# A change to a kernel

A Trainium2 kernel in raw Bass. Each change is traced through the code before it is run; then its result is given, and at the end why.

## The inputs

From the reference program:

~~~python
D_MODEL = 1024
BATCH = 1
SEQ = 256
DEPTH = 2
D_MIX = D_MODEL
POOL_WIDTH = D_MIX // 4
POOL_WINDOWS = (2, 4, 8, 16)
POOL_GROUP_DIM = POOL_WIDTH // len(POOL_WINDOWS)
NSA_WIDTH = D_MIX - POOL_WIDTH
N_Q_HEADS = 8
HEAD_DIM = NSA_WIDTH // N_Q_HEADS
N_KV_GROUPS = 2
HEADS_PER_GROUP = N_Q_HEADS // N_KV_GROUPS
KV_WIDTH = N_KV_GROUPS * HEAD_DIM
N_BRANCHES = 3
CMP_STRIDE = 16
CMP_BLOCK = 2 * CMP_STRIDE
SLC_BLOCK = 64
N_SELECT = 16
WINDOW = 512
Q_BLOCK = 128
D_FF = 2816
D_IN = POOL_WIDTH + NSA_WIDTH + 6 * KV_WIDTH + N_BRANCHES * N_Q_HEADS
ALPHA = (2.0 * DEPTH) ** 0.25
BETA = (8.0 * DEPTH) ** -0.25
LN_EPS = 1e-5
NEG_BIG = -1e30
SEL_BIG = 1e30
GRID_W = 64
CTX_LEN = 256
HEAD_DIM_2 = 64
A_Q_HEADS = 8
A_KV_HEADS = 2
B_HEADS = 4
B_KEY_DIM = 128
B_VAL_DIM = 128
HGRN_CHUNK = 32
C_HEADS = 16
NA_ROWS = 8
NA_COLS = 16
CONV_W = 3
ROPE_THETA = 10000.0
EPS = 1e-6
ATTN_SCALE = HEAD_DIM_2 ** -0.5
HGRN_SCALE = B_KEY_DIM ** -0.5
N_EVEN = (DEPTH + 1) // 2
def setup_inputs(seed=0):
    out = dict(first_inputs(seed))
    for name, value in second_inputs(seed + 1).items():
        if name != "x":
            out[name + "_2"] = value
    return out
def setup_inputs(seed=0):
    import zlib
    import numpy as np
    out = dict(_drawn_inputs(seed))
    spreads = {}
    factors = {'pool_scale': 8.0,
     'cmp_pos_k': 57.01,
     'cmp_pos_v': 8.0,
     'even_q_norm_2': 6.966,
     'even_k_norm_2': 8.0,
     'odd_rpb_2': 8.0,
     'ffn_conv_b_2': 4.206}
    for name, (base, spread) in spreads.items():
        noise = np.random.default_rng([zlib.crc32(name.encode()), seed]).standard_normal(out[name].shape)
        drawn = base * np.exp(spread * noise) if base else spread * noise
        out[name] = jnp.asarray(drawn.astype(out[name].dtype))
    for name, factor in factors.items():
        out[name] = (out[name] * factor).astype(out[name].dtype)
    return out
~~~

## The kernel

This version passes the check below. Parts that the changes do not touch are left out, as marked.

~~~python
from contextlib import ExitStack, contextmanager
import numpy as np
import concourse.bass as bass
from concourse import mybir
class Buffers:
    pass
class Conv:
    def __init__(self, tap, bias):
        self.tap, self.bias = tap, bias
F32 = mybir.dt.float32
F32R = mybir.dt.float32r
ALU = mybir.AluOpType
# ... lines 13 to 15 left out
P = 128
D = 1024
FT = D // P
S = 256
# ... lines 20 to 31 left out
HD = 96
NH = 8
NG = 2
HPG = NH // NG
KVW = NG * HD
STRIDE = 16
CBLK = 32
NC = S // STRIDE - 1
# ... lines 40 to 63 left out
PAR_TILES = 7
# ... lines 65 to 152 left out
    def __init__(self, eng, sem, base=0):
        self.eng, self.sem, self.base, self.n = eng, sem, base, 0
# ... lines 155 to 159 left out
    for dst, src in ahead:
# ... lines 161 to 192 left out
def ln_scalar(act, k, s, t, par_g, par_b):
# ... lines 194 to 196 left out
    def second_half(tt):
        act.wait_ge(s["ln_shift"], tt + 1)
        act.activation(t.z[:, tt, BANK:D], k.ps[:, 2 * tt + 1, :], ACT.Identity, bias=t.shift[:, tt:tt + 1],
                       scale=t.rstd[:, tt:tt + 1]).then_inc(s["z1_ready"], 1)
# ... lines 201 to 206 left out
def turned(k, f, bank=4):
# ... lines 208 to 216 left out
def ln_buffers(nc, ctx):
    def sb(name, shape):
        return ctx.enter_context(nc.sbuf_tensor(f"{name}_{nc.next_id()}", shape, F32))
# ... lines 220 to 228 left out
def post_scalar(act, k, s, t, st=0):
    if st == 0:
        act.activation(t.shift[:, 0:1], k.eps[:, 1:2], ACT.Sqrt)
    for tt in range(TT):
        made, at = st * TT + tt + 1, 4 * st + 2 * tt
# ... lines 234 to 241 left out
def post_scale(dve, k, s, t, st=0):
    for tt in range(TT):
        made, at = st * TT + tt + 1, 4 * st + 2 * tt
# ... lines 245 to 268 left out
class Norm:
# ... lines 270 to 275 left out
    def scale(self, f, st):
# ... lines 277 to 304 left out
    def spread(self, pe, s):
# ... lines 306 to 339 left out
class Begin:
# ... lines 341 to 347 left out
    def __init__(self, nc, ctx, k, w):
        self.k, self.w = k, w
        self.rows = ctx.enter_context(nc.sbuf_tensor("par_rows", [P, PAR_TILES, P], F32))
# ... lines 351 to 360 left out
    def load_vectors(self, act, s):
        w, rows = self.w, self.rows
        act.wait_ge(s["rows_zeroed"], 1)
        act.activation(self.warm[96:P, :], rows[96:P, 2, 0:1], ACT.Copy)
        for name, tile, r in self.VECTORS:
            a = w[name]
            src = a.rearrange("(r p) -> r p", p=P) if len(a.shape) == 1 else a.rearrange("l (r p) -> (l r) p", p=P)
            act.dma_start(rows[r:r + src.shape[0], tile, :], src).then_inc(s["rows_in"], 16)
    def load_rest(self, sp, s):
        w, rows = self.w, self.rows
        for dst, src in self.consts:
# ... lines 372 to 392 left out
    def turn_x(self, pe, s):
# ... lines 394 to 396 left out
        for f in range(FT):
            for tt in range(TT):
                at = f % 2 * S + tt * P
# ... lines 400 to 408 left out
    def turn_rest(self, pe, s, step):
# ... lines 410 to 415 left out
        if step in (2, 3):
# ... lines 417 to 421 left out
            for i in range(FT // 2):
                f = (step - 2) * (FT // 2) + i
                for tt in range(TT):
                    at = i % 2 * S + tt * P
# ... lines 426 to 450 left out
def ffn_phase(nc, k, w_gate, w_up, w_down, src, ln=None, conv=None, post=None, mod=None, loaded=None, ahead=(), reloads=False, begin=None, norm=None):
# ... lines 452 to 460 left out
    with ExitStack() as ctx:
        def sb(name, shape, dt=F32):
            return ctx.enter_context(nc.sbuf_tensor(f"{name}_{nc.next_id()}", shape, dt))
# ... lines 464 to 485 left out
        with phase(nc, names) as (block, s):
# ... lines 487 to 620 left out
            def _(act):
# ... lines 622 to 630 left out
                def step(t, n, fixed):
# ... lines 632 to 641 left out
                    else:
                        for a in range(2):
                            act.wait_ge(s["c_ready"], t * 2 + (a + 1))
                            act.activation(cv[n][:, a, :], c[n][:, a, :], ACT.Identity, bias=conv.bias(t, a),
                                           scale=conv.tap(1, t, a)).then_inc(s["mid_ready"], 1)
# ... lines 647 to 697 left out
            def _(dve):
# ... lines 699 to 708 left out
                def step(t, n, fixed):
# ... lines 710 to 719 left out
                    if conv is not None:
# ... lines 721 to 725 left out
                        for a in range(2):
                            dve.wait_ge(s["mid_step"], t * 4 + (a + 1))
                            dve.scalar_tensor_tensor(cv[n][:, a, 0:S - 1], c[n][:, a, 1:S], conv.tap(2, t, a),
                                                     cv[n][:, a, 0:S - 1], ALU.mult, ALU.add).then_inc(s["mid_step"], 1)
# ... lines 730 to 741 left out
                    dve.tensor_tensor(h_lo[n][:, :], hid[n][:, :], h_hi[n][:, :].bitcast(F32), ALU.subtract).then_inc(s["h_ready"], 1)
# ... lines 743 to 758 left out
                for f in range(FT if not norm else 0):
                    if begin:
                        dve.wait_ge(s["x_used"], f // 2 + 1)
                    dve.tensor_copy(x_hi[:, f, :], src(f)).then_inc(s["x_hi"], 1)
# ... lines 763 to 778 left out
def ffn_both_phase(nc, k, b, w_gate, w_up, w_down, conv, gains, loaded, ahead, l):
# ... lines 780 to 786 left out
    T = S + CTX
    with ExitStack() as ctx:
        def sb(name, shape, dt=F32):
            return ctx.enter_context(nc.sbuf_tensor(f"{name}_{nc.next_id()}", shape, dt))
# ... lines 791 to 807 left out
        with phase(nc, names) as (block, s):
# ... lines 809 to 847 left out
            def _(pe):
# ... lines 849 to 855 left out
                def first_gate_up():
                    for f in range(FT):
                        pe.wait_ge(s["x_hi"], f + 1)
                        for n in range(2):
                            for a in range(2):
                                if f == 0:
                                    pe.wait_ge(s["w_hi"], 2 * n + a + 1)
# ... lines 863 to 925 left out
            def _(act):
                def hi_gu(t, n, a, fixed):
                    if a == 0:
                        act.wait_ge(gu_in[n], 16 * (fixed - n) + 32 if fixed is not None else (t - n) * 16 + 32)
                    act.activation(gu_hi[n][:, a, :, :], wgu[n][:, a, :, :], ACT.Copy).then_inc(s["w_hi"], 1)
                def hi_dn(t, n, fixed):
                    act.wait_ge(dn_in[n], 8 * (fixed - n) + 16 if fixed is not None else (t - n) * 8 + 16)
                    act.activation(dn_hi[n][:, :], wdn[n][:, :], ACT.Copy).then_inc(s["w_hi"], 1)
# ... lines 934 to 941 left out
                def step(t, n, fixed):
# ... lines 943 to 945 left out
                    for a in range(2):
                        act.activation(cv[n][:, a, :, :].rearrange("p s t -> p (s t)"), gu(n, a), ACT.Identity, bias=conv.bias(t, a),
                                       scale=conv.tap(1, t, a)).then_inc(s["mid_ready"], 1)
# ... lines 949 to 975 left out
            def _(dve):
                def lo_gu(n, a, made, first=False):
                    dve.wait_ge(s["w_hi"], made)
# ... lines 979 to 983 left out
                def lo_dn(n, made):
                    dve.wait_ge(s["w_hi"], made)
                    dve.tensor_tensor(dn_lo[n][:, :], wdn[n][:, :], dn_hi[n][:, :].bitcast(F32), ALU.subtract).then_inc(s["dn_split"], 1)
                def lo_pair(i):
# ... lines 988 to 992 left out
                    dve.tensor_tensor(ch_lo[n][:, :, :], ctx_hid[:, 2 * i:2 * i + 2, :], ch_hi[n][:, :, :].bitcast(F32),
                                      ALU.subtract).then_inc(s["pair_lo"], 1)
                def step(t, n, fixed):
# ... lines 996 to 999 left out
                    for a in range(2):
                        dve.scalar_tensor_tensor(cv[n][:, a, :, 1:S], streams(n, a)[:, :, 0:S - 1], conv.tap(0, t, a),
                                                 cv[n][:, a, :, 1:S], ALU.mult, ALU.add).then_inc(s["mid_step"], 1)
                    for a in range(2):
                        dve.wait_ge(s["mid_step"], t * 4 + (a + 1))
                        dve.scalar_tensor_tensor(cv[n][:, a, :, 0:S - 1], streams(n, a)[:, :, 1:S], conv.tap(2, t, a),
                                                 cv[n][:, a, :, 0:S - 1], ALU.mult, ALU.add).then_inc(s["mid_step"], 1)
# ... lines 1007 to 1015 left out
                    dve.tensor_tensor(h_lo[n][:, :], hid[n][:, :], h_hi[n][:, :].bitcast(F32), ALU.subtract).then_inc(s["h_ready"], 1)
# ... lines 1017 to 1037 left out
def out_phase(nc, k, chunks, ln=None, post=None, ahead=(), stream=None, raw=None):
    names = ["w0_in", "w1_in", "w2_in", "hi_made", "lo_made", "chunk_done", "ahead_in"] + (LN_SEMS if ln else POST_SEMS)
    LAST = len(chunks) - 1
    SLOTS = 3
    with ExitStack() as ctx:
        def sb(name, shape):
            return ctx.enter_context(nc.sbuf_tensor(f"{name}_{nc.next_id()}", shape, F32R))
        w_hi, w_lo = sb("out_w_hi", [P, SLOTS, D]), sb("out_w_lo", [P, SLOTS, D])
        y_hi, y_lo = sb("out_y_hi", [P, SLOTS, S]), sb("out_y_lo", [P, SLOTS, S])
        t = ln_buffers(nc, ctx)
        if stream is not None:
            chunks = [(y, raw[:, n % SLOTS, :]) for n, y in enumerate(chunks)]
        with phase(nc, names) as (block, s):
# ... lines 1051 to 1060 left out
            def _(pe):
# ... lines 1062 to 1066 left out
                for n, (y, _) in enumerate(chunks):
                    rows, m = y.shape[0], n % SLOTS
                    if n == 0:
                        for p, (a, b) in enumerate(((y_hi, w_hi), (y_hi, w_lo), (y_lo, w_hi))):
                            pe.wait_ge(s["lo_made"] if p else s["hi_made"], p or 2)
                            for tt in range(TT):
                                for c in range(2):
                                    last = pe.matmul(k.ps[:, 2 * tt + c, :], a[0:rows, m, tt * P:(tt + 1) * P], b[0:rows, m, c * BANK:(c + 1) * BANK],
# ... lines 1075 to 1078 left out
                    for tt in range(TT):
                        for c in range(2):
                            for p, (a, b) in enumerate(((y_hi, w_hi), (y_hi, w_lo), (y_lo, w_hi))):
                                last = pe.matmul(k.ps[:, 2 * tt + c, :], a[0:rows, m, tt * P:(tt + 1) * P], b[0:rows, m, c * BANK:(c + 1) * BANK],
# ... lines 1083 to 1089 left out
            def _(act):
                for n, (y, moving) in enumerate(chunks):
                    rows, m = y.shape[0], n % SLOTS
# ... lines 1093 to 1096 left out
                    act.activation(w_hi[0:rows, m, :], moving, ACT.Copy).then_inc(s["hi_made"], 1)
                    act.activation(y_hi[0:rows, m, :], y, ACT.Copy).then_inc(s["hi_made"], 1)
# ... lines 1099 to 1103 left out
            def _(dve):
                for n, (y, moving) in enumerate(chunks):
                    rows, m = y.shape[0], n % SLOTS
                    dve.wait_ge(s["hi_made"], 2 * n + 1)
                    dve.tensor_tensor(w_lo[0:rows, m, :], moving, w_hi[0:rows, m, :].bitcast(F32), ALU.subtract).then_inc(s["lo_made"], 1)
                    dve.wait_ge(s["hi_made"], 2 * n + 2)
                    dve.tensor_tensor(y_lo[0:rows, m, :], y, y_hi[0:rows, m, :].bitcast(F32), ALU.subtract).then_inc(s["lo_made"], 1)
# ... lines 1111 to 1113 left out
                    post_vector(dve, k, s, t, *post)
def mixer1_columns():
    tok = [(U0, U0 + 256, 0), (VS0, VS0 + KVW, 256), (VW0, D_IN, 256 + KVW)]
    keys = [(KC0, KC0 + 2 * KVW, 0), (KS0, KS0 + KVW, 2 * KVW), (KW0, KW0 + KVW, 3 * KVW)]
# ... lines 1118 to 1124 stand in the diff
    names = ["x_hi", "piece_hi", "piece_lo", "w_in", "pool_in", "cmp_in", "pos_in", "tok_done", "tok_used", "feat_done", "feat_used", "q_done", "q_used",
             "pos_turned", "pos_ready", "blocks_ready", "taps_done", "taps_kept", "hid_done", "hid_ready", "rep_zeroed", "rep_ready", "v_done", "cmp_done", "band_done", "band_used",
             "mix_done", "gate_ready"]
    with ExitStack() as ctx:
        def sb(name, shape, dt=F32):
# ... lines 1130 to 1136 stand in the diff
        pos_rows = sb("pos_rows", [CBLK, 2, HD])
        pos = sb("pos_T", [HD, 2, CBLK])
        flat = sb("cmp_blocks", [HD, 2 * CBLK * NG * NC + TAP_COLS - NG * NC])
        blocks = flat[:, 0:2 * CBLK * NG * NC].rearrange("d (n c g b) -> d n c g b", n=2, c=CBLK, g=NG)
        part = sb("cmp_parts", [P, 2, HD])
        hidden = sb("cmp_hidden", [HD, 2, NG, NC])
        rep = sb("cmp_hidden_v", [HD, NG, HPG, 32])
        pool_w = sb("pool_w_b", [P, 2, POOL_C])
        band = spare[:, CBLK * HD:CBLK * HD + TT * len(POOL_WINDOWS) * S].rearrange("p (a g t) -> p a g t", a=TT, t=S)
# ... lines 1146 to 1155 stand in the diff
                    sp.dma_start(pos_rows[:, n, :], w[f"cmp_pos_{kv}"][l]).then_inc(s["pos_in"], 16)
                for dst, src in column_loads(w_q, w["w_in"].rearrange("l (f p) n -> l p f n", p=P)[l], mixer1_columns()[2]):
                    sp.dma_start(dst, src).then_inc(s["w_in"], 16)
                w1_in = [w[f"cmp_{kv}_w1"].rearrange("l (c d) j -> l d c j", d=HD)[l] for kv in "kv"]
                sp.dma_start(w1[0][:, :, :], w1_in[0]).then_inc(s["cmp_in"], 16)
                for n, kv in enumerate("kv"):
                    sp.dma_start(w2[:, n, :], w[f"cmp_{kv}_w2"][l]).then_inc(s["cmp_in"], 16)
                pw = w["pool_w"].rearrange("l (a b) c d -> l b c a d", b=2)
                for b in range(2):
                    sp.dma_start(pool_w[64 * b:64 * b + 64, :, :], pw[l, b]).then_inc(s["pool_in"], 16)
                sp.wait_ge(s["tok_done"], TT)
                sp.dma_start(band, w["c_band"]).then_inc(s["pool_in"], 16)
# ... lines 1168 to 1177 stand in the diff
                    for bank, col, n in ((tt, 0, 256 + KVW), (2 + tt, 256 + KVW, KVW + 3 * NH)):
                        for f in range(FT):
                            last = pe.matmul(k.ps[:, bank, 0:n], k.x_T[:, f, tt * P:(tt + 1) * P], m.w_tok[:, f, col:col + n],
                                             start=(f == 0), stop=(f == FT - 1), skip_group_check=True)
                    last = pe.matmul(k.ps[:, 2 + tt, KVW:KVW + 3 * NH], k.one_row[0:1, :], k.b_gate[0:1, :], start=False,
                                     stop=True, skip_group_check=True)
                    last.then_inc(s["tok_done"], 1)
                pe.wait_ge(s["pos_in"], 32)
# ... lines 1186 to 1207 stand in the diff
                        last = pe.matmul(k.ps[64 * (g % 2):64 * (g % 2) + 64, 2 + g // 2, 0:S], u_tok[:, tt, g * POOL_C:(g + 1) * POOL_C],
# ... lines 1209 to 1215 stand in the diff
                        at, j = (n * CBLK + c) * NG * NC, c % TAP_ROWS
                        last = pe.matmul(k.ps[j * TAP_COLS:(j + 1) * TAP_COLS, 4 + n, 0:HD], flat[:, at:at + TAP_COLS], w1[n][:, c, :],
                                         start=(c < TAP_ROWS), stop=(c >= CBLK - TAP_ROWS), skip_group_check=True)
                    last.then_inc(s["taps_done"], 1)
                pe.wait_ge(s["band_used"], 2)
                for g in range(4):
                    r = 64 * (g % 2)
# ... lines 1223 to 1234 stand in the diff
                                     skip_group_check=True)
                last.then_inc(s["v_done"], 1)
                pe.wait_ge(s["hid_ready"], 2)
                pe.matmul(k.ps[0:HD, 6, 0:NG * NC], w2[:, 0, :], hidden[:, 0, :, :].rearrange("d g b -> d (g b)"), start=True,
                          stop=True).then_inc(s["cmp_done"], 1)
            @block.gpsimd
            def _(pool):
                pool.memset(rep[:, :, :, :], 0.0).then_inc(s["rep_zeroed"], 1)
                pool.memset(m.kc_T[:, :, :], 0.0).then_inc(s["rep_zeroed"], 1)
                pool.memset(flat[:, 2 * CBLK * NG * NC:2 * CBLK * NG * NC + TAP_COLS - NG * NC], 0.0).then_inc(s["rep_zeroed"], 1)
            @block.scalar
            def _(act):
# ... lines 1247 to 1253 stand in the diff
                    hi(i)
                for tt in range(TT):
                    act.wait_ge(s["tok_done"], tt + 1)
# ... lines 1257 to 1270 stand in the diff
                        hi(i)
                    kept(i - 2)
                act.wait_ge(s["band_done"], 1)
                for a in range(2):
                    act.activation(pooled[:, a, :], k.ps[:, 2 + a, 0:S], ACT.Copy).then_inc(s["band_used"], 1)
                for n in (1, 0):
                    act.wait_ge(s["hid_done"], 2 - n)
                    act.activation(hidden[:, n, :, :].rearrange("d g b -> d (g b)"), k.ps[0:HD, n, 0:NG * NC], ACT.Gelu_apprx_tanh).then_inc(s["hid_ready"], 1)
                act.wait_ge(s["cmp_done"], 1)
                act.wait_ge(s["rep_zeroed"], 3)
                act.activation(m.kc_T[:, :, 0:NC], k.ps[0:HD, 6, 0:NG * NC].rearrange("d (g b) -> d g b", g=NG), ACT.Copy)
# ... lines 1282 to 1289 stand in the diff
                for i in range(2):
                    lo(i)
                dve.wait_ge(s["pos_turned"], 1)
                dve.tensor_copy(pos[:, :, :].rearrange("d n c -> d (n c)"), k.ps[0:HD, 7, 0:2 * CBLK]).then_inc(s["pos_ready"], 1)
                for tt in range(TT):
                    dve.wait_ge(s["tok_done"], tt + 1)
                    dve.tensor_copy(u_tok[:, tt, :], k.ps[:, tt, 0:256])
                    dve.tensor_copy(m.v_slc[:, tt, :], k.ps[:, tt, 256:256 + KVW]).then_inc(s["tok_used"], 2)
                    dve.wait_ge(s["gate_ready"], tt + 1)
# ... lines 1299 to 1315 stand in the diff
                    dve.tensor_copy(part[:, n, :], k.ps[:, 4 + n, 0:HD]).then_inc(s["taps_kept"], 1)
                dve.wait_ge(s["rep_zeroed"], 3)
                dve.wait_ge(s["hid_ready"], 1)
                dve.tensor_copy(rep[:, :, :, 0:NC], hidden[:, 1, :, :].unsqueeze(2).broadcast_to([HD, NG, HPG, NC])).then_inc(s["rep_ready"], 1)
# ... lines 1320 to 1323 left out
                for g in range(NG):
                    dve.tensor_tensor(m.v_blk[:, g, :, :], k.ps[:, 7, g * HD:(g + 1) * HD].unsqueeze(1).broadcast_to([P, HPG, HD]),
                                      k.unit[:, :].unsqueeze(2).broadcast_to([P, HPG, HD]), ALU.mult)
def mixer1_attend(nc, k, m, w, l):
    names = ["cs_done", "cs_kept", "c_done", "c_step", "c_exp", "c_zeroed", "c_ready", "ct_done", "ct_kept", "yc_done", "yc_kept", "s_done", "max_ready", "e_ready", "rs_step",
             "t_done", "t_kept", "pv_done", "sum_step", "y_turned", "y_kept", "out_w"]
    UNITS = [(h, tt) for h in range(NH) for tt in (1, 0)]
    NU = len(UNITS)
    BLOCKS = [(g, tt) for g in range(NG) for tt in (1, 0)]
    CHUNKS = [2 * ((c * P + P - 1) // HD) + 1 for c in range(NH * HD // P)]
    PAD = 32
    LAG = 4
    with ExitStack() as ctx:
        def sb(name, shape):
            return ctx.enter_context(nc.sbuf_tensor(f"{name}_{nc.next_id()}", shape, F32))
# ... lines 1339 to 1341 left out
        nmax_c, sums_c, rs_c = (sb(name, [P, TT, NH]) for name in ("nmax_c", "sums_c", "rs_c"))
        ec = sb("ec_b", [P, TT, NH, NC])
        ec_pad = sb("ec_pad", [P, TT, NH, PAD])
        ptc = sb("ptc_b", [P, TT * NG, P])
        cs = sb("c_by_block", [P, NG, S])
        y = sb("y_tok", [P, TT, NH * HD])
        with phase(nc, names) as (block, s):
# ... lines 1349 to 1361 left out
            cs_bank = k.ps[:, 7, :].rearrange("p (g t) -> p g t", g=NG)
            cp_bank = k.ps[:, 7, :].rearrange("p (a g n) -> p a g n", a=TT, g=NG)
            c_bank = k.ps[:, 7, :].rearrange("p (a h n) -> p a h n", a=TT, h=NH)[:, :, :, 0:NC]
            ct_bank = k.ps[:, 7, :].rearrange("p (i t) -> p i t", i=TT * NG)
            yc_bank = k.ps[:, 7, 0:HPG * HD]
            y_bank = k.ps[:, 7, 0:S]
            @block.tensor
            def _(pe):
                def compressed_by_block():
                    for g in range(NG):
                        for j in range(HPG):
                            last = pe.matmul(cs_bank[j * PAD:(j + 1) * PAD, g, :], m.kc_T[:, g, :], m.q_T[:, g * HPG + j, :], start=True, stop=True,
                                             skip_group_check=True)
                    last.then_inc(s["cs_done"], 1)
                def compressed():
                    pe.wait_ge(s["cs_kept"], 1)
                    for tt in range(TT):
                        for g in range(NG):
                            pe.matmul(cp_bank[:, tt, g, :], cs[:, g, tt * P:(tt + 1) * P], k.ident[:, :], start=(tt == 0 and g == 0), stop=False,
                                      skip_group_check=True)
                    pe.matmul(c_bank, k.ident[:, :], k.cmp_mask[:, :, :].unsqueeze(2).broadcast_to([P, TT, NH, NC]), start=False, stop=True,
# ... lines 1383 to 1448 left out
            def _(dve):
                c = Chain(dve, s["c_step"])
                def compressed_max():
                    dve.wait_ge(s["c_done"], 1)
                    c.link(dve.tensor_reduce(nmax_c[:, :, :], c_bank, AX.X, ALU.max))
                    dve.tensor_tensor(ec[:, :, :, :], c_bank, nmax_c[:, :, :].unsqueeze(3).broadcast_to([P, TT, NH, NC]),
                                      ALU.subtract).then_inc(s["c_step"], 1)
# ... lines 1456 to 1480 left out
                def add(u, b):
                    h, tt = UNITS[u]
                    part = y[:, tt, h * HD:(h + 1) * HD]
                    if b == 0:
                        dve.wait_ge(s["pv_done"], u + 1)
                        dve.wait_ge(s["rs_step"], 3 * u + 3)
                        dve.wait_ge(s["yc_kept"], BLOCKS.index((h // HPG, tt)) + 1)
                    else:
                        dve.wait_ge(s["sum_step"], 2 * u + 1)
                    dve.scalar_tensor_tensor(part, o_bank(u, b), rs[:, u, b:b + 1], part, ALU.mult, ALU.add).then_inc(s["sum_step"], 1)
# ... lines 1491 to 1503 left out
            def _(act):
                act.wait_ge(s["cs_done"], 1)
                act.activation(cs[:, :, :], cs_bank, ACT.Copy).then_inc(s["cs_kept"], 1)
                for u in range(NU + LAG + 2):
# ... lines 1508 to 1529 left out
                    if 3 <= u < 3 + len(BLOCKS):
                        g, tt = BLOCKS[u - 3]
                        act.wait_ge(s["yc_done"], u - 2)
                        act.activation(y[:, tt, g * HPG * HD:(g + 1) * HPG * HD], yc_bank, ACT.Copy).then_inc(s["yc_kept"], 1)
# ... lines 1534 to 1537 left out
def mixer1(nc, k, w, l, m, ffn_ahead):
    with ExitStack() as ctx:
        def sb(name, shape):
            return ctx.enter_context(nc.sbuf_tensor(f"{name}_{nc.next_id()}", shape, F32))
        m.q_T = sb("q_T", [HD, NH, S])
        m.k_T = sb("k_T", [HD, NG, 2, S])
# ... lines 1544 to 1558 left out
        for at, name, plus in ((1, "pre_mix", 1.0), (2, "post_mix", 0.0), (4, "pre_ffn", 1.0), (5, "post_ffn", 0.0)):
# ... lines 1560 to 1567 left out
class Bias:
    PER = 5
# ... lines 1570 to 1573 left out
        self.out, self.pick, self.rows, self.rows_T = out, pick, rows, rows_T
    def mask(self, pool, s):
        pool.memset(self.rows[:, :, DX:32], NEG).then_inc(s["bias_masked"], 1)
# ... lines 1577 to 1583 left out
    def products(self, pe, k, s, banks):
        pe.wait_ge(s["rpb_ready"], 1)
        m = BIAS_ROWS * CH
        for n in banks:
            if n >= 4:
                pe.wait_ge(s["bias_used"], n - 3)
            for c in range(n * self.PER, min((n + 1) * self.PER, GW)):
                at = c % self.PER * m
                last = pe.matmul(k.ps[:, 2 + n % 4, at:at + m], self.pick(c), self.rows_T[:, :], start=True, stop=True, skip_group_check=True)
            last.then_inc(s["bias_done"], 1)
    def keep(self, eng, copy, k, s, banks):
        for n in banks:
            m = min(self.PER, GW - n * self.PER)
            eng.wait_ge(s["bias_done"], n + 1)
# ... lines 1598 to 1602 left out
def prenorm_phase(nc, k, b, l, streams, ahead=(), first=False, bias=None):
    names = ["sq_done", "acc_step", "acc_done", "sum_done", "std_done", "r_done", "scaled", "n_done", "ahead_in"]
    names += Bias.SEMS if bias else []
    c0, n = streams[0] * S, len(streams) * S
    ALONE, ADDED, OWN = (0, 1, 2), (3, 4), (5, 6, 7)
    with ExitStack() as ctx:
        def sb(name, shape):
            return ctx.enter_context(nc.sbuf_tensor(f"{name}_{nc.next_id()}", shape, F32))
        sq = sb("squares", [P, FT, n])
        total, std, r = sq[:, 5, :], sq[:, 6, :], sq[:, 7, :]
        with phase(nc, names) as (block, s):
# ... lines 1614 to 1616 left out
            def affine(f, st):
                at = f
# ... lines 1619 to 1623 left out
            def _(act):
                for f in ALONE + ADDED:
                    act.activation(sq[:, f, :], k.x_T[:, f, c0:c0 + n], ACT.Square).then_inc(s["sq_done"], 1)
# ... lines 1627 to 1629 left out
                act.activation(std, k.ps[:, 0, 0:n], ACT.Sqrt, bias=k.eps[:, 1:2], scale=1.0 / D).then_inc(s["std_done"], 1)
# ... lines 1631 to 1635 left out
                for f in range(FT):
                    act.wait_ge(s["n_done"], f + 1)
                    for st in streams:
                        if (f, st) not in by_vector:
                            h, scale, shift = affine(f, st)
# ... lines 1641 to 1660 left out
            def _(dve):
# ... lines 1662 to 1680 left out
                for f in range(FT + 1):
                    if f < FT:
                        dve.tensor_tensor(b.h_T[:, f, c0:c0 + n], k.x_T[:, f, c0:c0 + n], r, ALU.mult).then_inc(s["n_done"], 1)
                    for st in streams:
                        if (f - 1, st) in by_vector:
                            dve.wait_ge(s["n_done"], f)
                            h, scale, shift = affine(f - 1, st)
# ... lines 1688 to 1690 left out
def gqa_buffers(nc, ctx, w):
    def sb(name, shape):
        return ctx.enter_context(nc.sbuf_tensor(f"{name}_{nc.next_id()}", shape, F32))
# ... lines 1694 to 1696 left out
    m.k_T = sb("gqa_k_T", [P, GKV, S + CTX])
# ... lines 1698 to 1705 left out
def gqa_project(nc, k, b, m, hgrn):
# ... lines 1707 to 1709 left out
    with ExitStack() as ctx:
        def sb(name, shape):
            return ctx.enter_context(nc.sbuf_tensor(f"{name}_{nc.next_id()}", shape, F32))
# ... lines 1713 to 1782 left out
def gqa_attend(nc, k, b, m, ahead):
# ... lines 1784 to 1786 left out
    SETS = [(j, g) for j in range(NP) for g in range(GKV)]
    UNITS = [(i, tt) for i in range(len(SETS)) for tt in range(TILES)]
    NU = len(UNITS)
    with ExitStack() as ctx:
        def sb(name, shape):
            return ctx.enter_context(nc.sbuf_tensor(f"{name}_{nc.next_id()}", shape, F32))
        q_T = sb("gqa_q_T", [P, len(SETS), S + CTX])
# ... lines 1794 to 1796 left out
        with phase(nc, names) as (block, s):
# ... lines 1798 to 1810 left out
            def _(pe):
                def scores(u):
# ... lines 1813 to 1817 left out
                    for hh in range(2):
                        rows = slice(HD2 * hh, HD2 * hh + HD2)
# ... lines 1820 to 1832 left out
                def values(u):
# ... lines 1834 to 1838 left out
                    for c in range(n):
                        for hh in range(2):
                            rows = slice(HD2 * hh, HD2 * hh + HD2)
# ... lines 1842 to 1856 left out
            def _(dve):
                def scale(u):
# ... lines 1859 to 1900 left out
def odd_attend(nc, k, b, w, wq, spare, ahead):
# ... lines 1902 to 1907 left out
    Q, K, V = range(3)
    ITEMS = [(V, 0), (V, 1), (K, 0), (Q, 0), (K, 1), (Q, 1)]
    FIRST = 4
    with ExitStack() as ctx:
        def sb(name, shape, dt=F32):
            return ctx.enter_context(nc.sbuf_tensor(f"{name}_{nc.next_id()}", shape, dt))
        h_hi, h_lo = sb("odd_h_hi", [P, FT, S + CTX], F32R), sb("odd_h_lo", [P, FT, S + CTX], F32R)
        w_hi, w_lo = (sb(f"odd_w_{x}", [P, 3, FT, 2, P], F32R) for x in ("hi", "lo"))
        T = S + CTX
        q_T = spare[:, 0:2 * S].rearrange("p (a n) -> p a n", a=2)
        k_T = spare[:, 2 * S:2 * S + 2 * T].rearrange("p (a n) -> p a n", a=2)
        at = 2 * S + 2 * T
# ... lines 1920 to 1923 left out
        with phase(nc, names) as (block, s):
            qk_in, v_in = [s["wqk0_in"], s["wqk1_in"]], [s["wv0_in"], s["wv1_in"]]
            cols = odd_columns(w)
            O_BANK, Q_BANK, K_BANK, V_BANK = 4, 5, 6, 7
# ... lines 1928 to 1964 left out
            def _(pe):
                SPLITS = ((w_hi, h_hi), (w_hi, h_lo), (w_lo, h_hi))
                def project(item, p):
                    bank, to = (Q_BANK, S) if item == Q else (K_BANK, T)
                    pe.wait_ge(s["w_lo"], split_count(item, p))
                    if p:
                        pe.wait_ge(s["proj_used"], proj_count(item, p - 1))
                    for f in range(FT):
                        for i, (wt, h) in enumerate(SPLITS):
                            last = pe.matmul(k.ps[:, bank, 0:to], wt[:, item, f, p % 2, :], h[:, f, 0:to], start=(f == 0 and i == 0),
                                             stop=(f == FT - 1 and i == 2))
                    last.then_inc(s["proj_done"], 1)
# ... lines 1977 to 2005 left out
                def scores(u):
# ... lines 2007 to 2010 left out
                    for hh in range(2):
                        rows = slice(HD2 * hh, HD2 * hh + HD2)
# ... lines 2013 to 2022 left out
                def values(u):
# ... lines 2024 to 2028 left out
                    for c in range(4):
                        for hh in range(2):
                            rows = slice(HD2 * hh, HD2 * hh + HD2)
# ... lines 2032 to 2060 left out
            def _(dve):
# ... lines 2062 to 2073 left out
                def scale(u):
# ... lines 2075 to 2177 left out
def hgrn_buffers(nc, ctx, w):
    def sb(name, shape):
        return ctx.enter_context(nc.sbuf_tensor(f"{name}_{nc.next_id()}", shape, F32))
# ... lines 2181 to 2189 left out
WRING = 3
# ... lines 2191 to 2195 left out
def hgrn_phase(nc, k, b, w, m, ahead):
# ... lines 2197 to 2207 left out
    SLOTS = [(K0, 0), (K0, 1), (K1, 0), (K1, 1), (Q, 0), (Q, 1), (VG01, 0), (VG01, 1), (VG23, 0), (VG23, 1)]
    LAST = BH - 1
    with ExitStack() as ctx:
        def sb(name, shape, dt=F32):
            return ctx.enter_context(nc.sbuf_tensor(f"{name}_{nc.next_id()}", shape, dt))
# ... lines 2213 to 2215 left out
        w_hi, w_lo = sb("hgrn_w_hi", [P, FT, WRING, P], F32R), sb("hgrn_w_lo", [P, FT, WRING, P], F32R)
# ... lines 2217 to 2236 left out
        with phase(nc, names) as (block, s):
# ... lines 2238 to 2263 left out
            def cross(d):
                l0, l1 = order(d, 0)
                c0, c1 = order(d, 1)
# ... lines 2267 to 2272 left out
            def _(sp):
                for p in range(RAWRING, 5 * BH):
                    sp.wait_ge(s["w_lo"], p - RAWRING + 1)
                    dst, src = hgrn_load(m, w, p)
# ... lines 2277 to 2565 left out
            def _(dve):
# ... lines 2567 to 2614 left out
                def cross_operands(i):
                    dve.wait_ge(s["side_done"], unit(i, NU - 1))
                    dve.wait_ge(s["tot_ready"], unit(i, NU - 1))
                    for d in range(2):
                        l0, l1 = order(d, 0)
                        c0, c1 = order(d, 1)
# ... lines 2621 to 2666 left out
def out_both_phase(nc, k, b, l, stream, raw):
# ... lines 2668 to 2670 left out
    with ExitStack() as ctx:
        def sb(name, shape, dt=F32R):
            return ctx.enter_context(nc.sbuf_tensor(f"{name}_{nc.next_id()}", shape, dt))
        w_hi, w_lo = sb("both_w_hi", [P, FT, D]), sb("both_w_lo", [P, FT, D])
# ... lines 2675 to 2678 left out
        with phase(nc, names) as (block, s):
# ... lines 2680 to 2687 left out
            def _(pe):
                for st in range(2):
                    for n in range(FT):
# ... lines 2691 to 2696 left out
                        for tt in range(TT):
                            at = st * S + tt * P
# ... lines 2699 to 2721 left out
def second_block(nc, k, w):
    with ExitStack() as ctx:
        def sb(stack, name, shape):
            return stack.enter_context(nc.sbuf_tensor(f"{name}_{nc.next_id()}", shape, F32))
# ... lines 2726 to 2747 left out
        with ExitStack() as outer:
# ... lines 2749 to 2754 left out
            rows = out_rows("even_w_out_2")
            hgrn_phase(nc, k, b, w, hgrn, [(out_raw[:, n, :], rows[n]) for n in range(OUT_SLOTS)])
        out_both_phase(nc, k, b, 0, rows, out_raw)
        with ExitStack() as outer:
# ... lines 2759 to 2769 left out
            rows = out_rows("odd_w_out_2")
# ... lines 2771 to 2774 left out
def build(nc, w, out):
    with ExitStack() as ctx:
        def sb(name, shape):
            return ctx.enter_context(nc.sbuf_tensor(f"{name}_{nc.next_id()}", shape, F32))
        k = Buffers()
        k.ps = ctx.enter_context(nc.psum_tensor("ps", [P, 8, BANK], F32))
# ... lines 2781 to 2813 left out
        for l in range(DEPTH):
# ... lines 2815 to 2817 left out
            with ExitStack() as inner:
                m = Buffers()
                m.w_tok = inner.enter_context(nc.sbuf_tensor(f"w_in_tok_{l}", [P, FT, 256 + 2 * KVW + 3 * NH], F32))
                m.w_keys = inner.enter_context(nc.sbuf_tensor(f"w_in_keys_{l}", [P, FT, 4 * KVW], F32))
# ... lines 2822 to 2835 left out
        rows = ctx.enter_context(nc.sbuf_tensor("out_rows", [P, TT, D], F32))
# ... lines 2837 to 2875 left out
~~~

## The check

Each version is built for the chip and then run in the instruction-level simulator with its race detector on. The run must end, and the outputs must be finite and agree with the reference within bounds. A version can fail by a data race, a semaphore race, a deadlock, NaN or inf, wrong values, a read of memory that it has not written, or a refusal by the build. The simulator fills memory that was never written with NaN and refuses most reads of bytes that still belong to an earlier tile. The race detector takes semaphore waits and drains, with what follows from them, as order. Queue order serves between TensorE's matmuls and transposes, except in the row-tile case below; on another engine it does not order a compute instruction's write after an earlier compute instruction's read, whatever the distance. It also counts as data races, when nothing orders them, two engines on one PSUM bank and 32-partition quadrant, reads included; two matmuls from different row tiles of one tiling mode into one bank and quadrant; and two Pool instructions in which different Q7 cores both read or both write the same 16 partitions, the cores being counted from each operand's start partition. A wait on an engine's compute instruction covers its earlier compute instructions. Most reads of SBUF or PSUM bytes last written under another tensor's name are refused, padding included.

## Change 1, to the kernel above

~~~diff
--- before.py
+++ after.py
@@ -1118,7 +1118,12 @@
     return tok, keys, [(Q0, Q0 + NH * HD, 0)]
 def column_loads(dst, src, columns):
     return [(dst[:, :, at:at + c1 - c0], src[:, :, c0:c1]) for c0, c1, at in columns]
-PIECES = 4 + NH // 2
+SHARE = P - HD
+PER_SPREAD = HD // SHARE
+KEY_TILES = [(0, 4), (1, 4), (2, 4), (3, 7), (5, 7), (6, 7)]
+QUERY_TILES = [(h, PER_SPREAD) for h in range(PER_SPREAD)] + [(HPG + h, HPG + PER_SPREAD) for h in range(PER_SPREAD)]
+NKT, NQT = len(KEY_TILES), len(QUERY_TILES)
+PIECES = NKT + NQT
 TAP_COLS = 32
 TAP_ROWS = P // TAP_COLS
 def mixer1_project(nc, k, m, w, l):
@@ -1130,7 +1135,7 @@
             return ctx.enter_context(nc.sbuf_tensor(f"{name}_{nc.next_id()}", shape, dt))
         w_q = sb("w_in_q", [P, FT, NH * HD])
         x_hi, x_lo = sb("mix_x_hi", [P, FT, S], F32R), sb("mix_x_lo", [P, FT, S], F32R)
-        w_hi, w_lo = sb("mix_w_hi", [P, 2, FT, KVW], F32R), sb("mix_w_lo", [P, 2, FT, KVW], F32R)
+        w_hi, w_lo = sb("mix_w_hi", [P, 2, FT, P], F32R), sb("mix_w_lo", [P, 2, FT, P], F32R)
         spare = m.w_tok[:, :, :].rearrange("p f n -> p (f n)")
         w1 = [sb("cmp_w1_b", [HD, CBLK, HD]), spare[0:HD, 0:CBLK * HD].rearrange("d (c j) -> d c j", j=HD)]
         w2 = sb("cmp_w2_b", [HD, 2, HD])
@@ -1146,10 +1151,19 @@
         u_tok = sb("u_tok", [P, TT, 256])
         pooled = sb("pooled", [P, 2, S])
         with phase(nc, names) as (block, s):
-            def piece(i):
-                return m.w_keys[:, :, i * KVW:(i + 1) * KVW] if i < 4 else w_q[:, :, (i - 4) * KVW:(i - 3) * KVW]
+            def pieces(i):
+                src = m.w_keys if i < NKT else w_q
+                own, spread = KEY_TILES[i] if i < NKT else QUERY_TILES[i - NKT]
+                at = spread * HD + i % PER_SPREAD * SHARE
+                return (slice(0, HD), src[:, :, own * HD:(own + 1) * HD]), (slice(HD, P), src[:, :, at:at + SHARE])
             def piece_used(eng, i):
-                eng.wait_ge(s["feat_done"] if i < 4 else s["q_done"], i + 1 if i < 4 else i - 3)
+                eng.wait_ge(s["feat_done"] if i < NKT else s["q_done"], i + 1 if i < NKT else i - NKT + 1)
+            def key_out(i):
+                return k.ps[:, (4, 5, 6, 7, 0, 1)[i], 0:S]
+            def query_out(n):
+                return key_out(n)
+            def share_rows(i):
+                return slice(i % PER_SPREAD * SHARE, (i % PER_SPREAD + 1) * SHARE)
             @block.sync
             def _(sp):
                 for n, kv in enumerate("kv"):
@@ -1168,10 +1182,10 @@
                 sp.dma_start(w1[1], w1_in[1]).then_inc(s["cmp_in"], 16)
             @block.tensor
             def _(pe):
-                def project(i, a, out):
+                def project(i, out):
                     for f in range(FT):
                         for p, (wt, x) in enumerate(((w_hi, x_hi), (w_hi, x_lo), (w_lo, x_hi))):
-                            last = pe.matmul(out, wt[:, i % 2, f, a * HD:(a + 1) * HD], x[:, f, :], start=(f == 0 and p == 0),
+                            last = pe.matmul(out, wt[:, i % 2, f, :], x[:, f, :], start=(f == 0 and p == 0),
                                              stop=(f == FT - 1 and p == 2), skip_group_check=True)
                     return last
                 for tt in range(TT):
@@ -1186,22 +1200,19 @@
                 for n in range(2):
                     last = pe.transpose(k.ps[0:HD, 7, n * CBLK:(n + 1) * CBLK], pos_rows[:, n, :], k.ident[0:CBLK, 0:CBLK])
                 last.then_inc(s["pos_turned"], 1)
-                for n in range(4):
+                for n in range(NKT):
                     if n == 3:
                         pe.wait_ge(s["pos_ready"], 1)
-                    pe.wait_ge(s["piece_lo"], n + 1)
-                    for g in range(NG):
-                        last = project(n, g, k.ps[0:HD, 4 + n, g * S:(g + 1) * S])
-                    last.then_inc(s["feat_done"], 1)
-                for n in range(NH // 2):
-                    if n < 2:
+                    if n == 4:
                         pe.wait_ge(s["tok_used"], 4 * TT)
-                    else:
-                        pe.wait_ge(s["q_used"], n - 1)
-                    pe.wait_ge(s["piece_lo"], n + 5)
-                    for a in range(2):
-                        last = project(n + 4, a, k.ps[0:HD, n % 2, a * S:(a + 1) * S])
-                    last.then_inc(s["q_done"], 1)
+                    pe.wait_ge(s["piece_lo"], 2 * n + 2)
+                    project(n, key_out(n)).then_inc(s["feat_done"], 1)
+                for n in range(NQT):
+                    if n < 2 * NG:
+                        pe.wait_ge(s["blocks_ready"], 2 * n + 2)
+                    pe.wait_ge(s["feat_used"], (1, 2, 3, 4, 6, 8)[n])
+                    pe.wait_ge(s["piece_lo"], 2 * (n + NKT) + 2)
+                    project(n + NKT, query_out(n)).then_inc(s["q_done"], 1)
                 pe.wait_ge(s["pool_in"], 48)
                 for g in range(4):
                     for tt in range(TT):
@@ -1209,7 +1220,7 @@
                                          band[:, tt, g, :], start=(tt == 0), stop=(tt == TT - 1), skip_group_check=True)
                 last.then_inc(s["band_done"], 1)
                 pe.wait_ge(s["cmp_in"], 64)
-                pe.wait_ge(s["blocks_ready"], 8)
+                pe.wait_ge(s["q_used"], 4)
                 pe.wait_ge(s["rep_zeroed"], 3)
                 for n in (1, 0):
                     for c in range(CBLK):
@@ -1223,12 +1234,11 @@
                     last = pe.matmul(k.ps[r:r + 64, 2 + g // 2, S:2 * S], pool_w[r:r + 64, g // 2, :], pooled[r:r + 64, g // 2, :],
                                      start=True, stop=True, skip_group_check=True)
                 last.then_inc(s["mix_done"], 1)
-                pe.wait_ge(s["q_used"], NH // 2)
+                pe.wait_ge(s["q_used"], 2 * NQT)
                 for n in (1, 0):
                     pe.wait_ge(s["taps_kept"], 2 - n)
                     pe.matmul(k.ps[0:HD, n, 0:TAP_COLS], part[:, n, :], k.pick[:, :], start=True, stop=True,
                               skip_group_check=True).then_inc(s["hid_done"], 1)
-                pe.wait_ge(s["feat_used"], 2)
                 pe.wait_ge(s["rep_ready"], 1)
                 for g in range(NG):
                     last = pe.matmul(k.ps[:, 7, g * HD:(g + 1) * HD], rep[:, g, :, :].rearrange("d r b -> d (r b)"), w2[:, 1, :], start=True, stop=True,
@@ -1247,7 +1257,8 @@
                 def hi(i):
                     if i >= 2:
                         piece_used(act, i - 2)
-                    act.activation(w_hi[:, i % 2, :, :], piece(i), ACT.Copy).then_inc(s["piece_hi"], 1)
+                    for to, src in pieces(i):
+                        act.activation(w_hi[:, i % 2, :, to], src, ACT.Copy).then_inc(s["piece_hi"], 1)
                 for f in range(FT):
                     act.activation(x_hi[:, f, :], k.x_T[:, f, 0:S], ACT.Copy).then_inc(s["x_hi"], 1)
                 for i in range(2):
@@ -1257,14 +1268,16 @@
                     act.activation(m.gates[:, tt, :], k.ps[:, 2 + tt, KVW:KVW + 3 * NH], ACT.Sigmoid).then_inc(s["gate_ready"], 1)
                     act.activation(m.v_win[:, tt, :], k.ps[:, 2 + tt, 0:KVW], ACT.Copy).then_inc(s["tok_used"], 2)
                 def kept(i):
-                    if i in (2, 3):
+                    if i < NKT:
                         act.wait_ge(s["feat_done"], i + 1)
-                        act.activation(m.k_T[:, :, i - 2, :], k.ps[0:HD, 4 + i, :].rearrange("d (g t) -> d g t", g=NG), ACT.Copy).then_inc(s["feat_used"], 1)
-                    elif i >= 4:
-                        n = i - 4
+                        for head, to, rows in ((KEY_TILES[i][0], slice(0, HD), slice(0, HD)), (KEY_TILES[i][1], share_rows(i), slice(HD, P))):
+                            if head >= 2 * NG:
+                                act.activation(m.k_T[to, head % NG, head // NG - 2, :], key_out(i)[rows, :], ACT.Copy).then_inc(s["feat_used"], 1)
+                    else:
+                        n = i - NKT
                         act.wait_ge(s["q_done"], n + 1)
-                        act.activation(m.q_T[:, 2 * n:2 * n + 2, :].rearrange("d h t -> d (h t)"), k.ps[0:HD, n % 2, :], ACT.Copy,
-                                       scale=HD ** -0.5).then_inc(s["q_used"], 1)
+                        for head, to, rows in ((QUERY_TILES[n][0], slice(0, HD), slice(0, HD)), (QUERY_TILES[n][1], share_rows(n), slice(HD, P))):
+                            act.activation(m.q_T[to, head, :], query_out(n)[rows, :], ACT.Copy, scale=HD ** -0.5).then_inc(s["q_used"], 1)
                 act.wait_ge(s["w_in"], 16)
                 for i in range(2, PIECES + 2):
                     if i < PIECES:
@@ -1282,8 +1295,9 @@
             @block.vector
             def _(dve):
                 def lo(i):
-                    dve.wait_ge(s["piece_hi"], i + 1)
-                    dve.tensor_tensor(w_lo[:, i % 2, :, :], piece(i), w_hi[:, i % 2, :, :].bitcast(F32), ALU.subtract).then_inc(s["piece_lo"], 1)
+                    for n, (to, src) in enumerate(pieces(i)):
+                        dve.wait_ge(s["piece_hi"], 2 * i + n + 1)
+                        dve.tensor_tensor(w_lo[:, i % 2, :, to], src, w_hi[:, i % 2, :, to].bitcast(F32), ALU.subtract).then_inc(s["piece_lo"], 1)
                 for f in range(FT):
                     dve.wait_ge(s["x_hi"], f + 1)
                     dve.tensor_tensor(x_lo[:, f, :], k.x_T[:, f, 0:S], x_hi[:, f, :].bitcast(F32), ALU.subtract)
@@ -1299,17 +1313,17 @@
                     g_cmp = m.gates[:, tt, :].rearrange("p (h b) -> p h b", b=3)[:, :, 0]
                     dve.tensor_scalar(g_cmp, g_cmp, k.any_cmp[:, tt:tt + 1], None, ALU.mult)
                 dve.wait_ge(s["pos_ready"], 1)
-                for n in range(2):
-                    lo(2 + n)
-                    dve.wait_ge(s["feat_done"], n + 1)
-                    for g in range(NG):
-                        toks = k.ps[0:HD, 4 + n, g * S:(g + 1) * S].rearrange("d (b c) -> d c b", c=STRIDE)
-                        for half in range(2):
-                            c0 = half * STRIDE
-                            dve.tensor_tensor(blocks[:, n, c0:c0 + STRIDE, g, :], toks[:, :, half:half + NC],
-                                              pos[:, n, c0:c0 + STRIDE].unsqueeze(2).broadcast_to([HD, STRIDE, NC]),
-                                              ALU.add).then_inc(s["blocks_ready"], 1)
-                for i in range(4, PIECES):
+                for i in range(2 * NG):
+                    lo(2 + i)
+                    n, g = i // NG, i % NG
+                    dve.wait_ge(s["feat_done"], i + 1)
+                    toks = key_out(i)[0:HD, :].rearrange("d (b c) -> d c b", c=STRIDE)
+                    for half in range(2):
+                        c0 = half * STRIDE
+                        dve.tensor_tensor(blocks[:, n, c0:c0 + STRIDE, g, :], toks[:, :, half:half + NC],
+                                          pos[:, n, c0:c0 + STRIDE].unsqueeze(2).broadcast_to([HD, STRIDE, NC]),
+                                          ALU.add).then_inc(s["blocks_ready"], 1)
+                for i in range(2 * NG + 2, PIECES):
                     lo(i)
                 for n in (1, 0):
                     dve.wait_ge(s["taps_done"], 2 - n)
~~~

### Trace

1. Hunks in order.
- Constants: SHARE=32, PER_SPREAD=3, NKT=NQT=6, PIECES=12 (was 8).
- `w_hi`, `w_lo` shrink to [P,2,FT,128].
- `pieces(i)` returns two column ranges; `piece_used` is recounted; `key_out` and `query_out` map to banks 4,5,6,7,0,1, columns 0:256, all 128 partitions.
- `project` takes a 128-column stationary.
- PE key and query loops: new waits on `tok_used`, `piece_lo`, `blocks_ready`, `feat_used`.
- Before the taps, `blocks_ready`>=8 becomes `q_used`>=4.
- Before the hidden matmuls, `q_used`>=12; `feat_used`>=2 is removed.
- ACT `hi` makes two copies; `kept` writes `k_T` and `q_T` from rows 0:96 and 96:128.
- DVE `lo` makes two subtracts; the blocks loop runs over 4 tiles; the rest is `lo(6..11)`.

2. Column coverage. `w_keys` holds 768 columns, 8 heads of 96. Own heads are 0,1,2,3,5,6. Head 4 is spread over i=0..2 (`at`=384,416,448), head 7 over i=3..5 (672,704,736, ending at 768). Query own heads are 0,1,2,4,5,6, with heads 3 and 7 spread. Since 6%3=0, `i % PER_SPREAD` in `pieces` equals the `n % PER_SPREAD` of `share_rows(n)`. In `kept`, `head % NG, head // NG - 2` sends 4→(0,0), 5→(1,0), 6→(0,1), 7→(1,1), as the old pieces 2 and 3 did. DVE uses n=i//2, g=i%2 for heads 0..3, matching old piece n, group g. Every row of `k_T` and `q_T` gets a writer.

3. Counts. `piece_hi` and `piece_lo` rise 2 per piece; `lo` waits 2i+n+1, and PE waits 2n+2 and 2(n+6)+2, last 24 = total. `feat_used`: tiles 0..3 give one each (own head <4 is skipped), reaching 1,2,3,4; tiles 4 and 5 give two each, reaching 6 and 8. The tuple (1,2,3,4,6,8) matches. `q_used` totals 12 = `2 * NQT`. Each of these semaphores has one incrementing engine.

4. Deadlock? ACT order: hi(2), kept(0), hi(3), kept(1), ... hi(i) needs project(i-2). Project(i) needs lo(i), which needs hi(i). DVE order: lo(2), wait `feat_done` 1, blocks, lo(3), ... lo(5), wait `feat_done` 4, blocks, lo(6..11). Query n=0 needs `blocks_ready` 2, `feat_used` 1 and lo(6); hi(6) needs `feat_done` 5, given before. Query n=5 needs `feat_used` 8 from kept(5), which follows hi(7), which needs `feat_done` 6. hi(8) needs `q_done` 1, hi(11) needs `q_done` 4. Each wait points to earlier work, so no cycle forms.

5. Slot reuse of `w_hi`/`w_lo`. hi(i) waits on project(i-2), which waited for `piece_lo` 2(i-2)+2, so DVE's read of that `w_hi` slot is done. lo(i) follows hi(i) and so follows project(i-2), the reader of the `w_lo` slot. Both are closed by `piece_used`.

6. Bank reuse by PE. Tile 3 writes bank 7 after `pos_ready` 1. Tiles 4 and 5 write banks 0 and 1 after `tok_used` 8, the full count. Query n<4 writes bank 4+n after `blocks_ready` 2n+2 (DVE reads) and `feat_used` n+1 (ACT read). Queries 4 and 5 write banks 0 and 1, read only by ACT in kept(4) and kept(5), after `feat_used` 6 and 8. All six query writes have their waits.

7. Two readers on one key bank. For i=0..3, after `feat_done` i+1, DVE reads `key_out(i)[0:HD, :]`, quadrants 0..2, and ACT reads `key_out(i)[rows, :]` with rows 96:128, quadrant 3. Nothing orders them. The Trainium skill, PSUM — Partial Sum Buffer, states that engines on different quadrants of one bank ran clean, and the check counts bank and quadrant together. The warning there about same-quadrant reads does not apply: the own-head copy on ACT is skipped for heads below 4, and DVE does not read tiles 4 and 5.

8. Taps: `k.ps[j * TAP_COLS:(j + 1) * TAP_COLS, 4 + n, 0:HD]` writes banks 5 and 4 in all four quadrants. Their last readers are kept(6) and kept(7), which bring `q_used` to 2 and 4; the new wait is 4. Is `flat` complete without `blocks_ready`>=8? Query n=3 waits `blocks_ready` 2·3+2=8 earlier on the PE stream, and again `piece_lo` 24 covers all earlier DVE instructions. The band matmuls read `u_tok` and write banks 2 and 3; the `tok_used` 8 wait at n==4 precedes them.

9. Banks 0,1,6,7 at the end. `pe.wait_ge(s["q_used"], 2 * NQT)` follows all of ACT's reads of banks 6 (query 2), 7 (query 3), 0 and 1 (queries 4, 5). It comes before the hidden matmuls, the `v_done` matmuls into bank 7 and the `cmp_done` matmul into bank 6. The removed `feat_used`>=2 guarded banks 6 and 7; the query waits up to 8 and this line replace it.

10. Neighbours on ACT and DVE. The two copies in `hi` write disjoint columns 0:96 and 96:128. In `kept`, consecutive copies write different heads or different row ranges of the spread head. Each element of `k_T` and `q_T` is written once. The two subtracts in `lo` are disjoint as well.

11. Operand legality. The matmul has K=128, M=128, N=256 in F32R; the output of 1 KiB sits in one bank, with one group per bank and `start` on the first matmul. All use the full row tile. The spread copy reads 32 partitions from 96 and writes 32 partitions from 0, 32 or 64. All starts lie on quadrant boundaries. Does ScalarE accept an output starting on another partition than its input? The Trainium skill, SBUF — State Buffer, describes each operand as having its own start address with one shared count of active channels, and both counts are 32 here. The start-partition refusal in the Trainium skill, VectorE: DVE Perf Modes, concerns SBUF inputs of vector instructions; this copy has a single PSUM input. F32R column offsets 0 and 96 are element-aligned. SBUF use shrinks.

12. Weight arrival. ACT has `act.wait_ge(s["w_in"], 16)` before hi(2..11), and `mixer1_columns()[2]` is one load, so `w_q` has landed before hi(6). `w_keys` is read by hi(0) at columns up to 416 and later up to 768; its load and the waits at the head of the PE block are in lines left out. The old code read columns 0:384 in hi(0), hi(1) with no wait in between, and no `w_keys` semaphore appears in this phase's names, which points to a load finished in an earlier phase.

13. Values. The three split products and their order over f are unchanged per output row, and the scale `HD ** -0.5` applies to both query parts, so the sums match.

14. Weighing. No fault follows from the printed lines. The riskiest accesses are the taps' write to banks 4 and 5, closed by `pe.wait_ge(s["q_used"], 4)`, and the unordered ACT and DVE reads of one key bank, closed by the row split at 96. The remaining doubt is the builder's acceptance of the partition-shifted ScalarE copy. The forecast is a pass.

Verdict before the run: it passes the check (chance of passing: 85 in 100).

### Result

The version passed the check. It also gave the right result on a Trainium2 chip.

## Why change 1 passed

A near version failed with a data race:

~~~text
PsumBankConflict: PSUM bank conflict (core 0): Activation READ(ps) and the earlier PE WRITE(ps) both use PSUM bank 4, partitions 96-127, and nothing orders them: the earlier instruction is PE instruction #1204 and engine Activation is only synchronized with PE instructions through #1185.
Prior Instruction I-1591 :  PE Matmult out=[dt.float32@ps_set+2304:[[4096, 128], [1, 256]]] in=[dt.float32r@mix_x_hi_1450_set+1536:[[2048, 128], [1, 256]], dt.float32r@mix_w_hi_1452_set+1792:[[2048, 128], [1, 128]]] start_tensor_calc=False stop_tensor_calc=False tile_size=(128, 128) tile_position=(0, 0) 
[cut]
~~~

From that version to this one:

~~~diff
--- before.py
+++ after.py
@@ -1160,7 +1160,7 @@
                 eng.wait_ge(s["feat_done"] if i < NKT else s["q_done"], i + 1 if i < NKT else i - NKT + 1)
             def key_out(i):
-                return k.ps[:, 4 + i // 2, i % 2 * S:(i % 2 + 1) * S]
+                return k.ps[:, (4, 5, 6, 7, 0, 1)[i], 0:S]
             def query_out(n):
-                return k.ps[:, n // 2 % 2, n % 2 * S:(n % 2 + 1) * S]
+                return key_out(n)
             def share_rows(i):
                 return slice(i % PER_SPREAD * SHARE, (i % PER_SPREAD + 1) * SHARE)
@@ -1202,11 +1202,14 @@
                 last.then_inc(s["pos_turned"], 1)
                 for n in range(NKT):
+                    if n == 3:
+                        pe.wait_ge(s["pos_ready"], 1)
+                    if n == 4:
+                        pe.wait_ge(s["tok_used"], 4 * TT)
                     pe.wait_ge(s["piece_lo"], 2 * n + 2)
                     project(n, key_out(n)).then_inc(s["feat_done"], 1)
                 for n in range(NQT):
-                    if n < 4:
-                        pe.wait_ge(s["tok_used"], 4 * TT)
-                    else:
-                        pe.wait_ge(s["q_used"], 2 * (n - 4) + 2)
+                    if n < 2 * NG:
+                        pe.wait_ge(s["blocks_ready"], 2 * n + 2)
+                    pe.wait_ge(s["feat_used"], (1, 2, 3, 4, 6, 8)[n])
                     pe.wait_ge(s["piece_lo"], 2 * (n + NKT) + 2)
                     project(n + NKT, query_out(n)).then_inc(s["q_done"], 1)
@@ -1218,6 +1221,5 @@
                 last.then_inc(s["band_done"], 1)
                 pe.wait_ge(s["cmp_in"], 64)
-                pe.wait_ge(s["blocks_ready"], 8)
-                pe.wait_ge(s["feat_used"], NKT + 2)
+                pe.wait_ge(s["q_used"], 4)
                 pe.wait_ge(s["rep_zeroed"], 3)
                 for n in (1, 0):
~~~

The fragile place is the PSUM placement of the projected tiles: TensorE moves on to tile i+1 while ScalarE and VectorE still read tile i.

The near version had `k.ps[:, 4 + i // 2, i % 2 * S:(i % 2 + 1) * S]`, so tiles 0 and 1 shared bank 4. `kept(0)` waits only for `feat_done` 1 and reads rows 96:128, while `project(1)`, gated by `piece_lo` 4 alone, writes the same bank. The message fits: bank 4, partitions 96-127, Activation synchronized only through #1185, PE write #1204 at `ps_set+2304`, which is 4·512+256, the second half of the bank. The reader is likely `kept(0)`; the message is cut.

The deciding rule is in the Trainium skill, PSUM — Partial Sum Buffer: two engines on one bank and quadrant collide even on disjoint columns. The message agrees. The kernel before the change also put two groups in one bank, but raised `feat_done` only after both.

`k.ps[:, (4, 5, 6, 7, 0, 1)[i], 0:S]` gives each key tile its own bank. Each reuse then has its wait: `pos_ready` 1 for bank 7, `tok_used` 8 for banks 0 and 1, `blocks_ready` 2n+2 and `feat_used` (1, 2, 3, 4, 6, 8) for the queries, `q_used` 4 before the taps rewrite banks 5 and 4, and `q_used` 12 before the hidden, `v_done` and `cmp_done` matmuls rewrite banks 0, 1, 7 and 6.

The trace in hindsight. One clause is false: step 12 places waits at the head of the PE block in lines left out, but that head stands in the diff and the printed kernel and has no wait before its first matmuls. Steps 6 to 9 decided it: every bank reuse by TensorE that the change touches was matched to its wait, and the ScalarE and VectorE reads were split at row 96. The trace listed the six distinct banks in step 1 but never asked what keeps `project(i+1)` off the bank being read, which is where the near version failed. The pass and the chip result settle step 11's doubt: the ScalarE copy from partitions 96:128 to 0, 32 or 64 builds and gives right values. Step 12 rested on left-out lines and a guess for the `w_keys` load, and took 8 as the full `tok_used` count in step 6 with `TT` unprinted; the race check raised neither.

To carry over. When a change re-tiles matmul outputs and signals each tile on its own, check that the tile TensorE writes next lies in another PSUM bank or quadrant than the one being read, or that TensorE first waits on its readers, since disjoint columns do not separate them. Then match every later rewrite of a bank to a wait on each of its readers.
